# A change to a kernel

A Trainium2 kernel in raw Bass. Each change is traced through the code before it is run; then its result is given, and at the end why.

## The inputs

From the reference program:

~~~python
D_MODEL = 1024
BATCH = 1
SEQ = 128
DEPTH = 1
DEC_BATCH = 1
DEC_SEQ = 512
PAST_LEN = 256
GRID_W = 64
D_CONV = 512
CONV_K = 31
D_MLSTM = 512
N_HEADS = 4
HEAD_DIM = D_MLSTM // N_HEADS
CHUNK = 64
N_GROUPS = 4
EXPERTS_PER_GROUP = 4
N_EXPERTS = N_GROUPS * EXPERTS_PER_GROUP
TOP_K_IN_GROUP = 2
D_EXPERT = 256
N_ADA = 6
EPS = 1e-6
N_IN = 2 * D_CONV + 4 * D_MLSTM + 4 * N_HEADS + 2 * D_MODEL
kernel_name = 'hybrid_conv_mlstm_hmoe_diffusion_step'
_drawn_inputs = setup_inputs
def setup_inputs(seed: int = 0) -> dict:
    key = jax.random.key(seed)
    ks = jax.random.split(key, 32)
    nrm = lambda k, shape, s: jax.random.normal(k, shape, jnp.float32) * s
    D = D_MODEL
    f_bias = jnp.linspace(3.0, 6.0, N_HEADS, dtype=jnp.float32)
    gate_sel = jnp.array([0.0, 1.0], jnp.float32)[None, None, :, None]
    b_gates = nrm(ks[12], (DEPTH, 2, 2, N_HEADS), 0.1) + gate_sel * f_bias
    return {
        'x_prompt': nrm(ks[0], (BATCH, SEQ, D), 1.0),
        'x_sample': nrm(ks[1], (DEC_BATCH, DEC_SEQ, D), 1.0),
        'state_C': nrm(ks[2], (DEC_BATCH, DEPTH, 2, N_HEADS, HEAD_DIM, HEAD_DIM), 0.3),
        'state_n': nrm(ks[3], (DEC_BATCH, DEPTH, 2, N_HEADS, HEAD_DIM), 0.3),
        'state_m': nrm(ks[4], (DEC_BATCH, DEPTH, 2, N_HEADS), 0.5),
        'c': nrm(ks[5], (DEC_BATCH, D), 1.0),
        'c_ctx': nrm(ks[6], (D,), 1.0),
        'norm1_g': 1.0 + nrm(ks[7], (DEPTH, D), 0.05),
        'w_ada': nrm(ks[8], (DEPTH, D, N_ADA * D), 0.5 * D ** -0.5),
        'b_ada': nrm(ks[9], (DEPTH, N_ADA * D), 0.02),
        'w_in': nrm(ks[10], (DEPTH, D, N_IN), D ** -0.5),
        'b_in': nrm(ks[11], (DEPTH, N_IN), 0.02),
        'b_gates': b_gates,
        'w_dw': nrm(ks[13], (DEPTH, CONV_K, D_CONV), CONV_K ** -0.5),
        'b_dw': nrm(ks[14], (DEPTH, D_CONV), 0.02),
        'conv_ln_g': 1.0 + nrm(ks[15], (DEPTH, D_CONV), 0.05),
        'conv_ln_b': nrm(ks[16], (DEPTH, D_CONV), 0.02),
        'w_conv_out': nrm(ks[17], (DEPTH, D_CONV, D), D_CONV ** -0.5),
        'mlstm_hn_g': 1.0 + nrm(ks[18], (DEPTH, D_MLSTM), 0.05),
        'w_mlstm_out': nrm(ks[19], (DEPTH, D_MLSTM, D), D_MLSTM ** -0.5),
        'w_o': nrm(ks[20], (DEPTH, D, D), D ** -0.5),
        'norm2_g': 1.0 + nrm(ks[21], (DEPTH, D), 0.05),
        'w_rg': nrm(ks[22], (DEPTH, D, N_GROUPS), D ** -0.5),
        'b_rg': nrm(ks[23], (DEPTH, N_GROUPS), 0.01),
        'w_re': nrm(ks[24], (DEPTH, D, N_EXPERTS), D ** -0.5),
        'b_re': nrm(ks[25], (DEPTH, N_EXPERTS), 0.01),
        'w_e_gate': nrm(ks[26], (DEPTH, N_EXPERTS, D, D_EXPERT), D ** -0.5),
        'w_e_up': nrm(ks[27], (DEPTH, N_EXPERTS, D, D_EXPERT), D ** -0.5),
        'w_e_down': nrm(ks[28], (DEPTH, N_EXPERTS, D_EXPERT, D), D_EXPERT ** -0.5),
        'norm_final_g': 1.0 + nrm(ks[29], (D,), 0.05),
    }
def setup_inputs(seed=0):
    import zlib
    import numpy as np
    out = dict(_drawn_inputs(seed))
    spreads = {}
    factors = {'state_C': 8.0,
     'state_n': 8.0,
     'state_m': 8.0,
     'b_dw': 8.0,
     'conv_ln_g': 6.649,
     'conv_ln_b': 7.014,
     'mlstm_hn_g': 8.0,
     'norm2_g': 2.88,
     'b_rg': 8.0,
     'b_re': 7.197}
    for name, (base, spread) in spreads.items():
        noise = np.random.default_rng([zlib.crc32(name.encode()), seed]).standard_normal(out[name].shape)
        drawn = base * np.exp(spread * noise) if base else spread * noise
        out[name] = __import__('jax').numpy.asarray(drawn.astype(out[name].dtype))
    for name, factor in factors.items():
        out[name] = (out[name] * factor).astype(out[name].dtype)
    return out
~~~

## The kernel

This version passes the check below. Parts that the changes do not touch are left out, as marked.

~~~python
from contextlib import ExitStack
import concourse.bass as bass
from concourse import mybir
P = 128
D = 1024
KT = D // P
TP, TL = 128, 512
T = TP + TL
NT = T // P
HALF = T // 2
H, HD = 4, 128
DI = H * HD
# ... lines 13 to 21 left out
YW = UW - 2 * PADW
NE, GE, NG = 16, 4, 4
# ... lines 24 to 29 left out
NS = NB + NB % 2
FILL = (NS - NE) // 2
CH = 2048
RING = 4
NGRP, GRP = 4, 32
NRAW_ADA = 8
# ... lines 36 to 42 left out
MUL, ADD, SUB, MAX, MIN = ALU.mult, ALU.add, ALU.subtract, ALU.max, ALU.min
V_CTX, V_C, V_G1, V_BSH, V_BSC, V_BA, V_BGA, V_BQ, V_BK, V_BV, V_BO, V_BMA, V_BMB, V_BDW, V_LG, V_LB, V_HN, NV = (
    0, 8, 16, 24, 32, 40, 44, 48, 52, 56, 60, 64, 72, 80, 84, 88, 92, 96)
C_A, C_GA, C_Q, C_K, C_V, C_O, C_IF = 0, 512, 1024, 1536, 2048, 2560, 3072
# ... lines 47 to 71 left out
UNITS = units()
G0 = len(UNITS)
WCOL = {"a": C_A, "ga": C_GA, "q": C_Q, "k": C_K, "v": C_V, "o": C_O, "gma": C_MA, "gmb": C_MB}
ZKINDS = tuple(WCOL)
def psum_tiles():
    out, by_unit = [], []
    for kind, i in UNITS:
# ... lines 79 to 82 left out
            mine = [(kind, 2 * i), (kind, 2 * i + 1)]
            if kind == "v" and i == 0:
                mine = [("gate", 0)] + mine
# ... lines 86 to 92 stand in the diff
def halved(g):
    return sum(kind != "ada" for kind, _ in UNITS[:g + 1])
# ... lines 95 to 101 stand in the diff
def chunk_order(first):
    return [0, 1, 2, 3, 4] if first == 0 else [0, 4, 3, 2, 1]
def build(nc, a, out):
    top = ExitStack()
    block_stack = ExitStack()
    def sem(name):
        return top.enter_context(nc.semaphore(name))
    def keep(name, shape, dt=F32):
        return top.enter_context(nc.sbuf_tensor(name, shape, dt))
# ... lines 111 to 114 left out
    ident = keep("ident", [P, P])
    identb = keep("identb", [P, P], BF16)
    ones = keep("ones", [P, P])
    onesb = keep("onesb", [P, P], BF16)
    mask = keep("mask", [P, 2, P], BF16)
    vcol = keep("vcol", [P, NV])
    taps = keep("taps", [P, CK * CT])
    cs = keep("cs", [P, KT, GRP])
    pick = keep("pick", [P, GRP])
# ... lines 124 to 129 stand in the diff
    bqs = keep("bqs", [P, CT])
    lgs = keep("lgs", [P, CT])
    K = 1024
    spans = []
    def place(name, at, shape, dt=F32):
        with ExitStack() as s:
            if at:
                s.enter_context(nc.sbuf_tensor(f"gap_{name}", [P, int(at)], mybir.dt.uint8))
            t = s.enter_context(nc.sbuf_tensor(name, shape, dt))
        return t
    w_h = place("w_h", 138 * K, [P, RING, CH], F32R)
    w_l = place("w_l", 170 * K, [P, RING, CH], F32R)
    w_raw = place("w_raw", 170 * K, [P, RING, CH])
    w_more = place("w_more", 138 * K, [P, RING, CH])
    hh = place("hh", 0, [P, KT, T], F32R)
    hl = place("hl", 20 * K, [P, KT, T], F32R)
    qt = place("qt", 40 * K, [P, H, T])
    kt = place("kt", 50 * K, [P, H, T])
    ktok = place("ktok", 60 * K, [P, H, NT, HD])
    VT0 = 70 * K
    vtok = place("vtok", VT0, [P, H, NT, HD + 1])
    SG0 = 80 * K + 256
    sga = place("sga", SG0, [P, KT, T])
# ... lines 153 to 159 stand in the diff
    pt = place("pt", SM0 + 4352, [P, 2, P])
    kw = place("kw", SM0 + 5376, [P, 2, P])
    st = place("st", SM0 + 6400, [P, T])
    cn = place("cn", SM0 + 8960, [P, 2, HD + 1])
    inter = place("inter", SM0 + 8960 + 1056, [P, HD + 1])
    num = place("num", SM0 + 8960 + 1056 + 544, [P, NT, HD + 1])
    dn = place("dn", SM0 + 8960 + 1056 + 544 + 2592, [P, 3, NT])
    cn0 = place("cn0", SM0 + 13248, [P, 2, HD + 1])
    cout = place("cout", SM0 + 13248 + 1056, [P, HD + 1])
# ... lines 169 to 174 stand in the diff
    lsq = place("lsq", SM0 + 6144, [P, 2, YW])
    hsq = place("hsq", 50 * K, [P, H * NT, HD])
    hrs = place("hrs", SM0 + 12288, [P, 3, H * NT])
    junk = place("junk", SG0, [P, NT, D])
    x5 = place("x5", 40 * K, [P, NT, D])
# ... lines 180 to 182 left out
    wgh = place("wgh", 63 * K, [P, KT, P], F32R)
    wgl = place("wgl", 67 * K, [P, KT, P], F32R)
    xt = place("xt", SG0, [P, KT, T])
    sgt = place("sgt", 40 * K, [P, 2, T])
    at = place("at", 45 * K, [P, 2, T])
    vt = place("vt", SG0, [P, 2, T])
    gz = place("gz", SG0 + 5 * K, [P, 6, T])
# ... lines 190 to 246 left out
    psum = top.enter_context(nc.psum_tensor("psum", [P, 8, 512], F32))
    flat = psum[:, :, :].rearrange("p b n -> p (b n)")
    x_in = [sem(f"x_in{i}") for i in range(NT)]
    vec_in, gw_in, late_in = sem("vec_in"), sem("gw_in"), sem("late_in")
    c_in, lo_early = sem("c_in"), sem("lo_early")
    more_in = [sem(f"more_in{i}") for i in range(RING)]
    state_in = [sem(f"state_in{i}") for i in range(2)]
    raw_in = [sem(f"raw_in{i}") for i in range(RING)]
    consts = sem("consts")
    down_in = [sem(f"down_in{i}") for i in range(2)]
    hi_done = sem("hi_done")
# ... lines 258 to 260 left out
    z_done = sem("z_done")
    z_free = sem("z_free")
    act_step = sem("act_step")
    dve_step = sem("dve_step")
    pe_start, cols_done = sem("pe_start"), sem("cols_done")
    x_ss, x_inv, x_rstd, x_scaled = sem("x_ss"), sem("x_inv"), sem("x_rstd"), sem("x_scaled")
# ... lines 267 to 273 stand in the diff
    u_done = sem("u_done")
    turn_done, turn_free = sem("turn_done"), sem("turn_free")
# ... lines 276 to 287 left out
        sem(n) for n in ("hn_inv", "hn_rstd", "hn_scaled", "hn_pe", "hmt_done"))
    o_done = sem("o_done")
    conv_step, ln_pe, ln_cent, ln_sq, ln_inv, ln_rstd, ln_norm, ln_y = (
        sem(n) for n in ("conv_step", "ln_pe", "ln_cent", "ln_sq", "ln_inv", "ln_rstd", "ln_norm", "ln_y"))
# ... lines 292 to 301 left out
        sem(n) for n in ("h2_ss", "h2_inv", "h2_rstd", "h2_dve", "h2_pe", "h2_ev", "lg_done"))
# ... lines 303 to 310 left out
        sem(n) for n in ("gu_done", "sil_done", "act_done", "at_done", "a_hi", "a_lo"))
# ... lines 312 to 315 left out
        sem(n) for n in ("f_scaled", "f_both", "f_gated", "f_sum", "f_ss", "f_inv", "f_rstd", "f_out"))
# ... lines 317 to 337 left out
    def head_psum(h):
        at = (6, 4)[h % 2] * 512
# ... lines 340 to 380 left out
    def routing(dve, then):
# ... lines 382 to 399 left out
        then(dve.scalar_tensor_tensor(out=plane(10, GE), in0=plane(9, GE), scalar=NEG, in1=plane(7, GE), op0=MUL, op1=ADD))
# ... lines 401 to 412 left out
        incl, base, blk, place_in = r1[:, 10, 0:NE], r1[:, 10, NE:2 * NE], full(11), full(12)
# ... lines 414 to 420 left out
        then(dve.scalar_tensor_tensor(out=base, in0=base, scalar=float(NE - 1), in1=iota[:, 0:NE], op0=ADD, op1=SUB))
        wide = lambda ap: ap.unsqueeze(1).to_broadcast([P, NT, NE])
        then(dve.tensor_tensor(blk, q, wide(base), ADD))
        then(dve.scalar_tensor_tensor(out=blk, in0=q, scalar=0.0, in1=blk, op0=ALU.is_gt, op1=MUL))
        then(dve.tensor_tensor(blk, blk, wide(iota[:, 0:NE]), ADD))
        then(dve.scalar_tensor_tensor(out=place_in, in0=q, scalar=-float(CAP), in1=pos, op0=MUL, op1=ADD))
# ... lines 427 to 440 left out
        for i in range(2):
            ins = dve.tensor_tensor(ob[:, i, :, 1, :], obh[:, i, :, :], over(iota[:, 0:NT], NS), MUL)
# ... lines 443 to 445 left out
        then(dve.scalar_tensor_tensor(out=r1[:, 17, 0:NS], in0=r1[:, 16, NS:2 * NS], scalar=float(P), in1=r1[:, 16, 0:NS],
                                      op0=MUL, op1=ADD))
        dve.tensor_copy(slot_i[:, :], r1[:, 17, 0:NS]).then_inc(slots, 1)
        then(dve.scalar_tensor_tensor(out=pair_of(6), in0=pair_of(2), scalar=float(CAP), in1=pair_of(4), op0=MUL, op1=ADD))
# ... lines 450 to 476 left out
    def experts_pool(pool):
# ... lines 478 to 492 left out
        def body(j, ahead, last=False):
            for s in range(2):
# ... lines 495 to 500 left out
                pool.tensor_tensor(down_l[s][:, 0, :], down_raw[s][:, 0, :], down_h[:, s, :].bitcast(F32),
                                   SUB).then_inc(d_lo, 1)
# ... lines 503 to 514 left out
        for t in range(NT):
            for i, buf in enumerate((ya, yb)):
                pool.indirect_dma_start(out=buf[:, t, :], out_offset=None, in_=y_d,
                                        in_offset=bass.IndirectOffsetOnAxis(ap=row_i[:, t, i:i + 1], axis=0),
                                        bounds_check=NS * CAP - 1).then_inc(yg_in[t], 16)
# ... lines 520 to 525 stand in the diff
        for g in LOAD_ORDER:
            kind, i = UNITS[g]
            src = wsrc(kind, i)
            if RING <= g < NRAW_ADA:
                sp.dma_start(chunk(w_more, g % RING, src.shape[1]), src).then_inc(more_in[g % RING], 16)
                continue
# ... lines 532 to 537 stand in the diff
                             a["x_sample"][0, (n % (NT - 1)) * P:(n % (NT - 1) + 1) * P, :]).then_inc(y_st[n % 2], 16)
            if g >= NRAW_ADA + RING and UNITS[g - RING][0] == "ada":
                ada = UNITS[g - RING][1]
                sp.wait_ge(z_free, TILE_AT["ada", ada] + 1)
                for v in range(2):
                    sp.dma_start(mod_d[NGRP * v:NGRP * (v + 1), (ada - 8) * 256:(ada - 7) * 256],
                                 modrow[v:P:GRP, :]).then_inc(mod_st, 16)
        def gate_up(s, b, pick, first):
            for c, name in enumerate(("w_e_gate", "w_e_up")):
# ... lines 547 to 549 left out
                else:
                    sp.wait_ge(gu_done, b - 1)
                sp.dma_start(chunk(w_raw, slot, KT), pick(a[name], "(p k) n -> p k n")).then_inc(raw_in[slot], 16)
        def down_weights(s, b, pick, first):
            if not first:
                sp.wait_ge(e_used, b - 1)
            sp.dma_start(chunk(down_raw[s], 0, 2), pick(a["w_e_down"], "(k p) n -> p k n")).then_inc(down_in[s], 16)
# ... lines 557 to 561 left out
        def h2_store(t):
            sp.wait_ge(h2_dve, t + 1)
# ... lines 564 to 592 left out
    def _(pool):
# ... lines 594 to 612 left out
        pool.affine_select(out=mask[:, 1, :], in_=mask[:, 1, :], compare_op=ALU.is_ge, fill=NEG, base=0,
                           pattern=[[-1, P]], channel_multiplier=1).then_inc(consts, 1)
        for g in range(NRAW_ADA, LOW_BY_DVE[0]):
            if g == UNIT_AT["v", 0] - 1:
                pool.wait_ge(h_lo, KT)
                pool.memset(gz[0:64, 5, :], 1.0).then_inc(consts, 1)
                pool.wait_ge(consts, 15)
                pool.memset(gz[0:32, 5, 0:T:P], 0.0).then_inc(consts, 1)
                pool.memset(gz[32:64, 5, P - 1:T:P], 0.0).then_inc(consts, 1)
                pool.wait_ge(consts, 17)
            if UNITS[g][0] == "ada" or g in EARLY_LOW:
                continue
            pool.wait_ge(hi_done, halved(g))
            pool.tensor_tensor(w_l[:, g % RING, :], w_raw[:, g % RING, :], w_h[:, g % RING, :].bitcast(F32),
                               SUB).then_inc(lo_done, 1)
        experts_pool(pool)
    @block.tensor
    def _(pe):
        def turn(dst, src, n=P):
            return pe.transpose(dst, src, ident[0:n, 0:n])
        pe.wait_ge(consts, 2)
        pe.wait_ge(c_in, 32)
        turn(psum[:, 7, 128:144], vrow[0:16, :], 16).then_inc(pe_start, 1)
        pe.wait_ge(cs_done, 1)
        def turn_vectors():
# ... lines 638 to 643 stand in the diff
                n = 2 * t + q
# ... lines 645 to 663 stand in the diff
                pe.wait_ge(h_lo, k + 1)
                for x, (w, r) in enumerate(((wh(k), hh), (wh(k), hl), (wl(k), hh))):
                    for q in range(2):
                        mm = pe.matmul(psum[:, p + q, 0:HALF], w, r[:, k, q * HALF:(q + 1) * HALF],
                                       start=(k == 0 and x == 0), stop=(k == KT - 1 and x == 2))
                if hook:
                    hook(k)
# ... lines 671 to 676 stand in the diff
            if n:
                pe.wait_ge(turn_free, n)
            src = vt[:, h % 2, :] if kind == "v" else kt[:, h, :]
            for t in range(NT):
                mm = turn(flat[:, 4 * 512 + t * P:4 * 512 + (t + 1) * P], src[:, t * P:(t + 1) * P])
            mm.then_inc(turn_done, 1)
        def gates_turn():
            pe.wait_ge(gate_rows, 1)
            pe.wait_ge(turn_free, 2 * H)
# ... lines 686 to 688 left out
            for t in range(NT):
                turn(psum[:, 6, t * 64:(t + 1) * 64], gz[0:64, 3, t * P:(t + 1) * P], 64)
            for ci, (h, d) in enumerate(CHAINS):
                col = 64 + 32 * d + h
                mm = pe.matmul(psum[:, 7, ci * NT:(ci + 1) * NT], ident[64:128, col:col + 1].to_broadcast([64, P]),
                               gz[64:128, 4, (0 if d else P - 1):T:P], start=True, stop=True)
            mm.then_inc(gate_pe, 1)
        def exponents(ci):
# ... lines 697 to 706 stand in the diff
            if ci:
                pe.wait_ge(num_done, NT * ci)
# ... lines 709 to 750 left out
        def channel_sums(n):
            for c in range(CT):
                if n == 0:
                    pe.wait_ge(hmt_done, H)
                    pe.wait_ge(conv_step, CK * CT)
                    src = conv[:, accp(c), 0:YW]
                else:
                    pe.wait_ge(ln_sq, c + 1)
                    src = lsq[:, c % 2, :]
# ... lines 760 to 766 left out
        def low_ready(g):
            if g in LOW_BY_DVE:
                pe.wait_ge(lo_part, LOW_PARTS * (LOW_BY_DVE.index(g) + 1))
            elif g in EARLY_LOW:
                pe.wait_ge(lo_early, EARLY_LOW.index(g) + 1)
            elif g in LATE_LOW:
                pe.wait_ge(lo_late, LATE_LOW.index(g) + 1)
# ... lines 774 to 785 stand in the diff
                    rows = slice(GRP * (k % NGRP), GRP * (k % NGRP + 1))
                    mm = pe.matmul(psum[rows, p, 0:256], cs[:, k, :], raw[:, g % RING, k * 256:(k + 1) * 256],
                                   start=(k < NGRP), stop=(k >= KT - NGRP))
# ... lines 789 to 804 stand in the diff
            if kind == "v" and i == 0:
                pe.wait_ge(wg_lo, 4)
# ... lines 807 to 829 left out
        for half in range(2):
            g = UNIT_AT["wc", half]
            low_ready(g + 1)
            for m in range(4):
                for br in range(2):
# ... lines 835 to 841 left out
                    for k in range(4):
                        if half == 0 and m == 0:
                            pe.wait_ge(b_lo, 4 * br + k + 1)
                        cols = slice(k * 512 + m * P, k * 512 + (m + 1) * P)
# ... lines 846 to 859 left out
        def logits(t):
# ... lines 861 to 864 left out
            for k in range(KT):
                rows = slice(GRP * (k % NGRP), GRP * (k % NGRP + 1))
# ... lines 867 to 930 left out
        def down(s, b, first=False):
# ... lines 932 to 937 left out
            for q in range(2):
                cols = lambda w, j: w[:, j * D + q * 512:j * D + (q + 1) * 512]
# ... lines 940 to 944 left out
        def body(j, first, last):
            for s in range(2):
# ... lines 947 to 956 left out
                split_matmuls(pe, psum[:, s, :], [(xh[:, s, k, :], xl[:, s, k, :], both(wh, k), both(wl, k))
                                                  for k in range(KT)]).then_inc(gu_done, 1)
# ... lines 959 to 964 left out
    def _(act):
        def raw_hi(g):
            raw_landed(act, g)
# ... lines 968 to 974 stand in the diff
            act.dma_start(vrow[row:row + n, :], src.rearrange("(r p) -> r p", p=P)).then_inc(
                c_in if row in (V_CTX, V_C) else vec_in, 16)
        act.dma_start(drow[:, :], a["w_dw"][0].rearrange("k (c p) -> (k c) p", p=P)).then_inc(vec_in, 16)
        act.dma_start(wgr[:, :, :], a["w_in"][0, :, C_IF:C_MA].rearrange("(k p) n -> p k n", p=P)).then_inc(gw_in, 16)
# ... lines 979 to 981 left out
        for t in range(NT):
            act.wait_ge(x_in[t], 16)
            act.activation(junk[:, t, :], x5[:, t, :], ACT.Square, accum_out=rms[:, t:t + 1]).then_inc(x_ss, 1)
# ... lines 985 to 999 stand in the diff
                    act.activation(wgh[:, :, 64 * f + 32 * d:64 * f + 32 * d + H],
                                   wgr[:, :, 8 * d + 4 * f:8 * d + 4 * f + H], ACT.Copy).then_inc(wg_hi, 1)
        def input_turned(t):
            for q in range(2):
# ... lines 1004 to 1010 stand in the diff
                act.wait_ge(num_done, NT * (ci - 2) + 2)
            act.dma_start(cn0[:, ci % 2, 0:HD], a["state_C"][0, 0, d, h]).then_inc(state_in[ci % 2], 16)
            act.dma_start(cn0[:, ci % 2, HD:HD + 1], a["state_n"][0, 0, d, h].rearrange("(p o) -> p o", o=1)).then_inc(state_in[ci % 2], 16)
        def turned(kind, h):
            n = h if kind == "v" else H + h
            act.wait_ge(turn_done, n + 1)
            src = flat[:, 4 * 512:4 * 512 + T].rearrange("p (t n) -> p t n", t=NT)
            dst = vtok[:, h, :, 0:HD] if kind == "v" else ktok[:, h, :, :]
            act.activation(dst, src, ACT.Copy).then_inc(turn_free, 1)
        def gates():
            act.wait_ge(gate_abs, 1)
            act.activation(gz[0:64, 2, :], gz[0:64, 2, :], ACT.Exp, scale=-1.0).then_inc(act_step, 1)
            act.wait_ge(act_step, 1)
            act.activation(gz[0:64, 2, :], gz[0:64, 2, :], ACT.Ln, bias=1.0).then_inc(gate_ln, 1)
        def gates2():
            act.wait_ge(gate_max, 1)
            for d in range(2):
                act.dma_start(out["new_m"][0, 0, d].rearrange("(h o) -> h o", o=1),
                              mend[32 * d:32 * d + H, :]).then_inc(m_st, 16)
            act.activation(gz[64:128, 4, :], gz[0:64, 1, :], ACT.Exp)
            act.activation(gz[0:64, 3, :], gz[0:64, 3, :], ACT.Exp, scale=-1.0).then_inc(gate_rows, 1)
# ... lines 1032 to 1037 left out
        def high_part(g, part):
            cols = slice(part * (CH // 2), (part + 1) * (CH // 2))
# ... lines 1040 to 1049 left out
        def chain(ci):
# ... lines 1051 to 1053 left out
            def weights(i):
# ... lines 1055 to 1057 left out
                src = psum[:, 4, (c - 1) * P:c * P] if c else psum[:, 5, 0:P]
# ... lines 1059 to 1084 left out
        def evacuate(tile, kind, i):
# ... lines 1086 to 1098 left out
            if (kind, i) == ("gmb", 7):
                act.wait_ge(ln_y, CT)
                act.wait_ge(o_done, H)
                for c in range(CT):
                    act.wait_ge(h_free, c + 1)
                    act.activation(hh[:, c, 0:TP], conv[:, accp(c), 0:TP], ACT.Copy)
                    act.activation(hh[:, c, TP:T].rearrange("p (r w) -> p r w", w=GW), lat(accp(c), U1 - U0), ACT.Copy).then_inc(b_hi, 1)
                for h in range(H):
                    if CT + h < KT - 1:
                        act.wait_ge(h_free, CT + h + 1)
                    else:
                        act.wait_ge(z_done, tile + 1)
                    act.activation(hh[:, CT + h, :], hmt[:, h, :], ACT.Copy).then_inc(b_hi, 1)
            act.wait_ge(z_done, tile + 1)
            bias = lambda base: vcol[:, base + i:base + i + 1]
            def z(dst, func, base, **more):
                act.activation(halves(dst), pair(tile), func, bias=bias(base), **more).then_inc(z_free, 1)
            if kind == "ada":
                if 1 <= tile <= NRAW_ADA:
# ... lines 1118 to 1124 stand in the diff
                z(sgt[:, i % 2, :], ACT.Sigmoid, V_BGA)
            elif kind == "a":
                z(at[:, i % 2, :], ACT.Identity, V_BA)
            elif kind == "gate":
                act.wait_ge(h_lo, KT)
                act.wait_ge(gsum_done, 1)
                act.activation(halves(gz[0:64, 0, :]), pair(tile, slice(0, 64)), ACT.Identity, bias=gsum[:, 0:1])
                act.activation(halves(gz[0:64, 1, :]), pair(tile, slice(64, P)), ACT.Identity,
                               bias=gsum[:, 1:2]).then_inc(z_free, 1)
# ... lines 1134 to 1145 left out
            elif kind == "q":
                act.wait_ge(u_done, CT)
                act.activation(halves(qt[:, i, :]), pair(tile), ACT.Identity, bias=bqs[:, i:i + 1],
                               scale=QS).then_inc(z_free, 1)
# ... lines 1150 to 1154 left out
            elif kind == "o":
# ... lines 1156 to 1158 left out
                for h in ((), (0, 1), (2, 3), ())[i]:
                    act.wait_ge(hn_pe, h + 1)
                    act.activation(hmt[:, h, :], head_psum(h), ACT.Copy,
                                   scale=vcol[:, V_HN + h:V_HN + h + 1]).then_inc(hmt_done, 1)
                if i == 3:
                    act.activation(sga[:, :, :], sga[:, :, :], ACT.Sigmoid).then_inc(sga_done, 1)
            elif kind == "gmb":
                act.wait_ge(o_done, H)
# ... lines 1167 to 1173 left out
                if i == 3:
                    act.wait_ge(ln_inv, 1)
                    act.activation(lnr[:, :], lnr[:, :], ACT.Sqrt).then_inc(ln_rstd, 1)
                    for c in range(CT):
                        act.wait_ge(ln_norm, c + 1)
                        act.activation(conv[:, accp(c), 0:YW], conv[:, accp(c), 0:YW], ACT.Silu,
                                       bias=vcol[:, V_LB + c:V_LB + c + 1], scale=vcol[:, V_LG + c:V_LG + c + 1]).then_inc(ln_y, 1)
        for g, (kind, i) in enumerate(UNITS):
            if NRAW_ADA + 2 <= g + 2 < G0 and kind != "wm" and UNITS[g + 2][0] != "ada" and g + 2 not in LOW_BY_DVE:
                raw_hi(g + 2)
            for tile, k, n in TILES_OF[g]:
# ... lines 1185 to 1199 stand in the diff
                act.wait_ge(mrow_done, 1)
                act.dma_start(mod2_d.rearrange("v (p c) -> p v c", p=P), mrow[:, :, :]).then_inc(mod2_st, 16)
                act.wait_ge(mod2_st, 16)
                act.wait_ge(b_lo, 8)
                for j, dst in enumerate((bg1, bsh, bsc)):
# ... lines 1205 to 1208 left out
                act.dma_start(rb[:, 0:NG], a["b_rg"][0:1, :].to_broadcast([P, NG])).then_inc(late_in, 16)
                act.dma_start(rb[:, NG:20], a["b_re"][0:1, :].to_broadcast([P, NE])).then_inc(late_in, 16)
            if kind == "wc":
                for m in range(4 * i, 4 * i + 4):
                    act.wait_ge(m_sum, m + 1)
                    act.activation(mh[:, m, :], mrg[:, m % 2, 0, :], ACT.Copy).then_inc(m_hi, 1)
                if i == 1:
                    act.wait_ge(ab_done, 16)
                    for t in range(NT):
                        src = a["x_prompt"][0] if t == 0 else a["x_sample"][0, (t - 1) * P:t * P, :]
                        act.dma_start(x2[:, t, :], src).then_inc(x2_in, 16)
        def w_hi(s, j, c):
            if c == 2:
                act.wait_ge(down_in[s], 16 * j + 16)
                act.activation(down_h[:, s, :], down_raw[s][:, 0, :], ACT.Copy).then_inc(d_hi, 1)
# ... lines 1224 to 1243 left out
        for n in range(2):
            act.wait_ge(rt_x, n + 1)
            src = rexp[n]
# ... lines 1247 to 1314 left out
    def _(dve):
        steps = [0]
        def then(ins):
            steps[0] += 1
            ins.then_inc(dve_step, 1)
            dve.wait_ge(dve_step, steps[0])
        dve.memset(cs[:, :, :], 0.0).then_inc(zeroed, 1)
        dve.wait_ge(consts, 2)
        dve.tensor_reduce(pick[:, :], ident[:, :].rearrange("p (j v) -> p v j", j=NGRP), AX, ADD).then_inc(pick_done, 1)
# ... lines 1324 to 1332 left out
        for t in range(NT):
            dve.tensor_scalar(x5[:, t, :], x5[:, t, :], rms[:, 8 + t:9 + t], None, MUL).then_inc(x_scaled, 1)
        def early_low(n):
            g = EARLY_LOW[n]
            dve.wait_ge(hi_done, halved(g))
# ... lines 1338 to 1360 stand in the diff
        dve.wait_ge(wg_hi, 4)
        for d in range(2):
            for f in range(2):
                dst = slice(64 * f + 32 * d, 64 * f + 32 * d + H)
                dve.tensor_tensor(wgl[:, :, dst], wgr[:, :, 8 * d + 4 * f:8 * d + 4 * f + H],
                                  wgh[:, :, dst].bitcast(F32), SUB).then_inc(wg_lo, 1)
        def conv_input(c):
            dve.wait_ge(z_free, TILE_AT["a", c] + 1)
            dve.tensor_tensor(conv[:, c, U0:U0 + TP], at[:, c % 2, 0:TP], sgt[:, c % 2, 0:TP], MUL)
            dve.tensor_tensor(lat(c, U1), at[:, c % 2, TP:T].rearrange("p (r w) -> p r w", w=GW),
                              sgt[:, c % 2, TP:T].rearrange("p (r w) -> p r w", w=GW), MUL).then_inc(u_done, 1)
        taken, last_tap, left_psum = [0], [0] * CT, [0] * CT
        acc_psum = flat[:, 6 * 512:6 * 512 + YW]
        def conv_taps(*taps_of):
            for n in range(max(last - first for _, first, last in taps_of)):
                for c, first, last in taps_of:
# ... lines 1377 to 1379 left out
                    src = conv[:, c, k:k + YW]
# ... lines 1381 to 1383 left out
                    if k == 0:
                        if c:
                            dve.wait_ge(conv_step, left_psum[c - 1])
                        ins = dve.tensor_scalar(after, src, w, vcol[:, V_BDW + c:V_BDW + c + 1], MUL, ADD)
                    else:
                        dve.wait_ge(conv_step, last_tap[c])
                        ins = dve.scalar_tensor_tensor(out=after, in0=src, scalar=w, in1=before, op0=MUL, op1=ADD)
# ... lines 1391 to 1407 left out
        dve.wait_ge(z_free, TILE_AT["gate", 0] + 1)
# ... lines 1409 to 1413 left out
        dve.wait_ge(consts, 17)
        then(dve.scalar_tensor_tensor(out=gz[0:64, 1, :], in0=gz[0:64, 1, :], scalar=0.0, in1=gz[0:64, 2, :], op0=MIN,
                                      op1=SUB))
        fwd = lambda n, a0, a1: gz[0:32, n, a0:a1]
        bwd = lambda n, a0, a1: gz[32:64, n, a1 - 1:(a0 - 1 if a0 else None):-1]
        for dirn in (fwd, bwd):
            dve.tensor_tensor_scan(dirn(2, 0, T), dirn(5, 0, T), dirn(1, 0, T), 0.0, MUL, ADD)
            dve.tensor_tensor_scan(dirn(3, 0, TP), dirn(1, 0, TP), dirn(0, 0, TP), 0.0, ADD, MAX)
            start = m0[0:32, :] if dirn is fwd else m0[32:64, :]
            ins = dve.tensor_tensor_scan(dirn(3, TP, T), dirn(1, TP, T), dirn(0, TP, T), start, ADD, MAX)
# ... lines 1424 to 1437 stand in the diff
        turned = flat[:, 4 * 512:4 * 512 + T].rearrange("p (t n) -> p t n", t=NT)
        em = psum[:, 6, 0:NT * 64].rearrange("p (t n) -> p t n", t=NT)
        for d in range(2):
            cols = slice(4 * d, 4 * d + H)
            dve.tensor_copy(tokg[:, 0, :, cols], turned[:, :, 32 * d:32 * d + H])
            dve.tensor_copy(tokg[:, 1, :, cols], turned[:, :, 64 + 32 * d:64 + 32 * d + H])
# ... lines 1444 to 1451 left out
        def weigh(n):
# ... lines 1453 to 1459 left out
            ins = dve.tensor_tensor(pt[:, n % 2, :], st[:, c * P:(c + 1) * P], wt[:, n % 2, :], MUL)
            if i < NT - 1:
                ins = dve.tensor_scalar(kw[:, n % 2, :], ktok[:, h, c, :], wt[:, n % 2, last:last + 1], None, MUL)
            ins.then_inc(p_done, 1)
        def low_part(j, part):
            g = LOW_BY_DVE[j]
            cols = slice(part * (CH // LOW_PARTS), (part + 1) * (CH // LOW_PARTS))
# ... lines 1467 to 1472 left out
        for n in range(NSTEP):
# ... lines 1474 to 1492 left out
            else:
                dve.wait_ge(t_done, (NT - 1) * ci + i)
                ins = dve.tensor_tensor(num[:, c, :], psum[:, 6, 0:HD + 1], inter[:, :], ADD)
                if i < NT - 1:
                    before = cn0[:, ci % 2, :] if i == 1 else cn[:, i % 2, :]
                    ins = dve.scalar_tensor_tensor(out=cn[:, (i + 1) % 2, :], in0=before,
                                                   scalar=decay[:, ci, c:c + 1], in1=upd, op0=MUL, op1=ADD)
                ins.then_inc(num_done, 1)
            if i == NT - 1:
# ... lines 1502 to 1508 left out
                else:
                    for t in range(NT):
                        ins = dve.scalar_tensor_tensor(out=ktok[:, h, t, :], in0=num[:, t, 0:HD], scalar=dn[:, 2, t:t + 1],
# ... lines 1512 to 1535 left out
        two = lambda t: t.rearrange("p (q n) -> p q n", q=2)
# ... lines 1537 to 1592 left out
        def add_mixed(n):
            half, t = n // NT, n % NT
            v, cols = min(t, 1), slice(half * 512, (half + 1) * 512)
# ... lines 1596 to 1598 left out
            ins = dve.tensor_tensor(x2[:, t, cols], x2[:, t, cols], tmp[:, n % 2, :], ADD)
# ... lines 1600 to 1708 left out
~~~

## The check

Each version is built for the chip and then run in the instruction-level simulator with its race detector on. The run must end, and the outputs must be finite and agree with the reference within bounds. A version can fail by a data race, a semaphore race, a deadlock, NaN or inf, wrong values, a read of memory that it has not written, or a refusal by the build. The simulator fills memory that was never written with NaN and refuses most reads of bytes that still belong to an earlier tile.

## Change 1, to the kernel above

~~~diff
--- before.py
+++ after.py
@@ -86,7 +86,9 @@
         by_unit.append([(len(out) + n, *m) for n, m in enumerate(mine)])
         out += mine
     return out, by_unit
-INPUT_AT = {2: (0,), 3: (1, 2), 4: (3, 4)}
+INPUT_AT = {0: (0,), 1: (1, 2), 2: (3, 4)}
+SPLIT_H = {3: 0, 4: 1, 6: 2, 7: 3}
+FIRST = (NRAW_ADA, NRAW_ADA + 1)
 TILES, TILES_OF = psum_tiles()
 TILE_AT = {m: n for n, m in enumerate(TILES)}
 UNIT_AT = {m: n for n, m in enumerate(UNITS)}
@@ -95,7 +97,9 @@
 LOW_BY_DVE = tuple(UNIT_AT["gma", i] + 2 for i in range(4))
 LOW_PARTS = 4
 EARLY_LOW = (NRAW_ADA, NRAW_ADA + 1)
-LOAD_ORDER = (0, 1, 2, 3, 4, 5, 8, 6, 7) + tuple(range(9, G0))
+LOAD_ORDER = (0, 1, 2, 3, 4, 8, 5, 6, 7) + tuple(range(9, G0))
+def bank_of(tile):
+    return 2 * (tile % 2) + (4 if tile in FIRST else 0)
 def loads_of_slot(g):
     return g // RING + (g < RING)
 LATE_LOW = tuple(g for g in range(UNIT_AT["o", 0] + 1, G0) if UNITS[g][0] != "ada")
@@ -124,6 +128,7 @@
     modrow = keep("modrow", [P, 256])
     sh1 = keep("sh1", [P, KT, 2])
     sc1 = keep("sc1", [P, KT, 2])
+    mods = keep("mods", [P, NRAW_ADA, 4])
     gbias = keep("gbias", [64, 4])
     m0 = keep("m0", [64, 1])
     rms = keep("rms", [P, 32])
@@ -153,7 +158,7 @@
     CV0 = 100 * K + 256
     conv = place("conv", CV0, [P, 6, UW + 2])
     SM0 = 119 * K
-    rrow = place("rrow", SM0, [64, T])
+    rsplit = place("rsplit", SM0, [P, T], F32R)
     tokg = place("tokg", SM0 + 2560, [P, 3, NT, 8])
     decay = place("decay", SM0 + 3072, [P, 8, NT])
     wt = place("wt", SM0 + 3328, [P, 2, P])
@@ -169,6 +174,7 @@
     gsum = place("gsum", SM0 + 13248 + 1056 + 544, [64, 2])
     mprev = place("mprev", SM0 + 13248 + 1056 + 576, [64, NT])
     mend = place("mend", SM0 + 13248 + 1056 + 608, [64, 1])
+    stacked = place("stacked", SM0 + 15104, [P, 64], F32R)
     hf = place("hf", 134 * K, [P, NT, HD])
     lnm = place("lnm", SM0, [P, YW])
     lnr = place("lnr", SM0 + 3072, [P, YW])
@@ -267,7 +273,7 @@
     xt_turned, xt_free = sem("xt_turned"), sem("xt_free")
     zeroed, cs_done, pick_done = sem("zeroed"), sem("cs_done"), sem("pick_done")
     gate_in, wg_hi, wg_lo = sem("gate_in"), sem("wg_hi"), sem("wg_lo")
-    tiny_done = sem("tiny_done")
+    tiny_done, mods_in = sem("tiny_done"), sem("mods_in")
     mod_st = sem("mod_st")
     h_hi, h_lo = sem("h_hi"), sem("h_lo")
     h_mod = sem("h_mod")
@@ -520,6 +526,15 @@
     block = top.enter_context(nc.Block())
     @block.sync
     def _(sp):
+        def gate_inputs():
+            sp.wait_ge(consts, 6)
+            for d in range(2):
+                for f in range(2):
+                    rows = slice(32 * d, 32 * d + H)
+                    c = C_IF + 8 * d + 4 * f
+                    sp.dma_start(gbias[rows, 2 * f:2 * f + 1], a["b_in"][0, c:c + H].rearrange("(h o) -> h o", o=1)).then_inc(gate_in, 16)
+                    sp.dma_start(gbias[rows, 2 * f + 1:2 * f + 2], a["b_gates"][0, d, f].rearrange("(h o) -> h o", o=1)).then_inc(gate_in, 16)
+                sp.dma_start(m0[rows, :], a["state_m"][0, 0, d].rearrange("(h o) -> h o", o=1)).then_inc(gate_in, 16)
         for t in range(NT):
             src = a["x_prompt"][0] if t == 0 else a["x_sample"][0, (t - 1) * P:t * P, :]
             sp.dma_start(x5[:, t, :], src).then_inc(x_in[t], 16)
@@ -532,6 +547,8 @@
             if g >= NRAW_ADA:
                 chunk_used(sp, g - (NRAW_ADA if g < NRAW_ADA + RING else RING))
             sp.dma_start(chunk(w_raw, g % RING, src.shape[1]), src).then_inc(raw_in[g % RING], 16)
+            if g == NRAW_ADA + RING - 1:
+                gate_inputs()
             n = g - 2 * NRAW_ADA
             if 0 <= n < NS - NE:
                 sp.dma_start(y_d[(NE + n) * CAP:(NE + n + 1) * CAP, :],
@@ -638,6 +655,7 @@
             pe.wait_ge(vec_in, VEC_IN)
             turn(psum[:, 6, 128:128 + NV], vrow[:, :], NV)
             turn(psum[:, 6, 256:256 + CK * CT], drow[:, :], CK * CT).then_inc(pe_start, 1)
+            pe.wait_ge(pick_done, 1)
         def turn_input(t):
             pe.wait_ge(x_scaled, t + 1)
             for q in range(2):
@@ -645,19 +663,19 @@
                 if n >= 2:
                     pe.wait_ge(xt_free, n - 1)
                 for k in range(4):
-                    mm = turn(psum[:, 1 + 2 * (n % 2), k * P:(k + 1) * P], x5[:, t, (4 * q + k) * P:(4 * q + k + 1) * P])
+                    mm = turn(psum[:, 2 + n % 2, k * P:(k + 1) * P], x5[:, t, (4 * q + k) * P:(4 * q + k + 1) * P])
                 mm.then_inc(xt_turned, 1)
         def tiny(g):
             pe.wait_ge(z_free, g + 1)
             for j in range(2):
-                at = 4 * (g % 2) + 2 * j
-                mm = pe.matmul(psum[:, 4 + g // 2, at:at + 2], modrow[:, j * P:(j + 1) * P], pick[:, 0:2],
+                at = 256 + 2 * j
+                mm = pe.matmul(psum[:, g % 2, at:at + 2], modrow[:, j * P:(j + 1) * P], pick[:, 0:2],
                                start=True, stop=True)
             mm.then_inc(tiny_done, 1)
         def open_tile(tile):
-            if tile >= 2:
+            if tile >= 2 and tile - 2 not in FIRST:
                 pe.wait_ge(z_free, tile - 1)
-            return 2 * (tile % 2)
+            return bank_of(tile)
         def gemm(tile, wh, wl, hook=None):
             p = open_tile(tile)
             for k in range(KT):
@@ -671,6 +689,34 @@
                 if tile == len(TILES) - 1 and k < KT - 1:
                     mm.then_inc(h_free, 1)
             mm.then_inc(z_done, 1)
+        def first_high(k):
+            pe.wait_ge(h_lo, k + 1)
+            pe.wait_ge(hi_done, halved(NRAW_ADA))
+            for j, tile in enumerate(FIRST):
+                w = w_h[:, NRAW_ADA % RING, k * 256 + j * P:k * 256 + (j + 1) * P]
+                for r in (hh, hl):
+                    for q in range(2):
+                        pe.matmul(psum[:, bank_of(tile) + q, 0:HALF], w, r[:, k, q * HALF:(q + 1) * HALF],
+                                  start=(k == 0 and r is hh), stop=False)
+        def first_low(j, k):
+            w = w_l[:, NRAW_ADA % RING, k * 256 + j * P:k * 256 + (j + 1) * P]
+            for q in range(2):
+                mm = pe.matmul(psum[:, bank_of(FIRST[j]) + q, 0:HALF], w, hh[:, k, q * HALF:(q + 1) * HALF],
+                               start=False, stop=(k == KT - 1))
+            return mm
+        def first_tiles():
+            for k in range(3, KT - 2):
+                first_high(k)
+            pe.wait_ge(lo_early, 1)
+            for k in range(KT - 2):
+                for j in range(2):
+                    first_low(j, k)
+            for k in range(KT - 2, KT):
+                first_high(k)
+            for j in range(2):
+                for k in range(KT - 2, KT):
+                    mm = first_low(j, k)
+                mm.then_inc(z_done, 1)
         def turn_tokens(kind, h):
             pe.wait_ge(z_free, TILE_AT[kind, h] + 1)
             n = h if kind == "v" else H + h
@@ -697,10 +743,10 @@
             h, d = CHAINS[ci]
             if ci:
                 pe.wait_ge(w_done, NT * ci)
-            row = ident[0:64, 32 * d + h:32 * d + h + 1].to_broadcast([64, P])
-            pe.matmul(psum[:, 4, :], row, rrow[:, P:T], start=True, stop=False)
+            row = stacked[:, 32 * d + h:32 * d + h + 1].to_broadcast([P, P])
+            pe.matmul(psum[:, 4, :], row, rsplit[:, P:T], start=True, stop=False)
             pe.matmul(psum[:, 4, :], identb[:, :], mask[:, d:d + 1, :].to_broadcast([P, 4, P]), start=False, stop=True)
-            pe.matmul(psum[:, 5, 0:P], row, rrow[:, 0:P], start=True, stop=False)
+            pe.matmul(psum[:, 5, 0:P], row, rsplit[:, 0:P], start=True, stop=False)
             pe.matmul(psum[:, 5, 0:P], identb[:, :], mask[:, d, :], start=False, stop=True).then_inc(r_done, 1)
         def scores(ci):
             h, _ = CHAINS[ci]
@@ -774,12 +820,17 @@
             else:
                 pe.wait_ge(lo_done, halved(g) - len(EARLY_LOW))
         STEP_AT = (2, 3, 5, 6)
+        turn_vectors()
         for g, (kind, i) in enumerate(UNITS):
             if kind in ("wc", "wm", "wo"):
                 continue
             if kind == "ada":
                 tile = TILE_AT[kind, i]
                 p = open_tile(tile)
+                if g < NRAW_ADA:
+                    p = g % 2
+                    if g >= 2:
+                        pe.wait_ge(mods_in, g - 1)
                 raw_landed(pe, g)
                 raw = w_more if RING <= g < NRAW_ADA else w_raw
                 for k in range(KT):
@@ -789,16 +840,19 @@
                 mm.then_inc(z_done, 1)
                 if g >= NRAW_ADA:
                     continue
-                if g == 0:
-                    turn_vectors()
-                    pe.wait_ge(pick_done, 1)
-                else:
-                    tiny(g - 1)
                 for t in INPUT_AT.get(g, ()):
                     turn_input(t)
+                if g >= NRAW_ADA - 2:
+                    first_high(2 * (g - NRAW_ADA + 2))
+                tiny(g)
+                if g == NRAW_ADA - 2:
+                    first_high(1)
                 if g == NRAW_ADA - 1:
-                    tiny(g)
                     pe.wait_ge(xt_free, 2 * NT)
+                    pe.wait_ge(mods_in, NRAW_ADA)
+                continue
+            if g == NRAW_ADA:
+                first_tiles()
                 continue
             low_ready(g)
             hi, lo = w_h[:, g % RING, :], w_l[:, g % RING, :]
@@ -968,7 +1022,7 @@
             if g < NRAW_ADA + RING:
                 chunk_used(act, g - RING)
             act.activation(w_h[:, g % RING, :], w_raw[:, g % RING, :], ACT.Copy).then_inc(hi_done, 1)
-        pair = lambda tile, rows=slice(0, P): psum[rows, 2 * (tile % 2):2 * (tile % 2) + 2, 0:HALF]
+        pair = lambda tile, rows=slice(0, P): psum[rows, bank_of(tile):bank_of(tile) + 2, 0:HALF]
         halves = lambda ap: ap.rearrange("p (q n) -> p q n", q=2)
         for row, src in VROWS:
             n = src.shape[0] // P
@@ -985,15 +1039,7 @@
         act.wait_ge(cols_done, 1)
         act.wait_ge(x_inv, 1)
         act.activation(rms[:, 8:8 + NT], rms[:, 8:8 + NT], ACT.Sqrt).then_inc(x_rstd, 1)
-        def gate_inputs():
-            act.wait_ge(consts, 6)
-            for d in range(2):
-                for f in range(2):
-                    rows = slice(32 * d, 32 * d + H)
-                    c = C_IF + 8 * d + 4 * f
-                    act.dma_start(gbias[rows, 2 * f:2 * f + 1], a["b_in"][0, c:c + H].rearrange("(h o) -> h o", o=1)).then_inc(gate_in, 16)
-                    act.dma_start(gbias[rows, 2 * f + 1:2 * f + 2], a["b_gates"][0, d, f].rearrange("(h o) -> h o", o=1)).then_inc(gate_in, 16)
-                act.dma_start(m0[rows, :], a["state_m"][0, 0, d].rearrange("(h o) -> h o", o=1)).then_inc(gate_in, 16)
+        def gate_weights():
             act.wait_ge(gw_in, 16)
             for d in range(2):
                 for f in range(2):
@@ -1004,7 +1050,7 @@
                 n = 2 * t + q
                 act.wait_ge(xt_turned, n + 1)
                 act.activation(xt[:, 4 * q:4 * q + 4, t * P:(t + 1) * P],
-                               psum[:, 1 + 2 * (n % 2), :].rearrange("p (k n) -> p k n", k=4), ACT.Copy).then_inc(xt_free, 1)
+                               psum[:, 2 + n % 2, :].rearrange("p (k n) -> p k n", k=4), ACT.Copy).then_inc(xt_free, 1)
         def load_state(ci):
             h, d = CHAINS[ci]
             if ci >= 2:
@@ -1118,7 +1164,8 @@
                     act.wait_ge(tiny_done, tile)
                 if i > NRAW_ADA:
                     act.wait_ge(mod_st, 32 * (i - NRAW_ADA))
-                act.activation(modrow[:, :], psum[:, 2 * (tile % 2), 0:256], ACT.Copy).then_inc(z_free, 1)
+                src = psum[:, tile % 2 if tile < NRAW_ADA else bank_of(tile), 0:256]
+                act.activation(modrow[:, :], src, ACT.Copy).then_inc(z_free, 1)
             elif kind == "ga":
                 if i >= 2:
                     act.wait_ge(u_done, i - 1)
@@ -1185,15 +1232,18 @@
                 evacuate(tile, k, n)
             for t in INPUT_AT.get(g, ()):
                 input_turned(t)
-            if g == NRAW_ADA - 2:
+            if g < NRAW_ADA:
+                act.wait_ge(tiny_done, g + 1)
+                act.activation(mods[:, g, :], psum[:, g % 2, 256:260], ACT.Copy).then_inc(mods_in, 1)
+            if g == NRAW_ADA - 3:
                 raw_hi(EARLY_LOW[0])
-            if NRAW_ADA // 2 <= g < NRAW_ADA:
-                for k in range(2 * g - NRAW_ADA, 2 * g - NRAW_ADA + 2):
+            if g in SPLIT_H:
+                for k in range(2 * SPLIT_H[g], 2 * SPLIT_H[g] + 2):
                     act.wait_ge(h_mod, k + 1)
                     act.activation(hh[:, k, :], xt[:, k, :], ACT.Copy).then_inc(h_hi, 1)
             if g == NRAW_ADA - 1:
                 raw_hi(EARLY_LOW[1])
-                gate_inputs()
+                gate_weights()
             if kind == "wc":
                 raw_hi(g + 3)
             if (kind, i) == ("wc", 0):
@@ -1338,23 +1388,24 @@
             dve.tensor_tensor(w_l[:, g % RING, :], w_raw[:, g % RING, :], w_h[:, g % RING, :].bitcast(F32),
                               SUB).then_inc(lo_early, 1)
         dve.wait_ge(xt_free, 2 * NT)
-        for k in range(KT):
-            if k == KT - 2:
+        for i in range(KT // 2):
+            if i == 3:
                 early_low(0)
-            if k % 2 == 0:
-                i, ks = k // 2, slice(k, k + 2)
-                dve.wait_ge(tiny_done, 2 * i + 2)
-                vec = lambda base: vcol[:, base + k:base + k + 2].unsqueeze(2).to_broadcast([P, 2, 2])
-                mods = psum[:, 4 + i, 0:8].rearrange("p (m k v) -> p m k v", m=2, k=2)
-                dve.tensor_tensor(sh1[:, ks, :], mods[:, 0, :, :], vec(V_BSH), ADD)
-                then(dve.tensor_tensor(sc1[:, ks, :], mods[:, 1, :, :], vec(V_BSC), ADD))
-                then(dve.scalar_tensor_tensor(out=sc1[:, ks, :], in0=sc1[:, ks, :], scalar=1.0, in1=vec(V_G1),
-                                              op0=ADD, op1=MUL))
-            for v, cols in ((0, slice(0, TP)), (1, slice(TP, T))):
-                ins = dve.tensor_scalar(xt[:, k, cols], xt[:, k, cols], sc1[:, k, v:v + 1], sh1[:, k, v:v + 1], MUL, ADD)
-            ins.then_inc(h_mod, 1)
-            dve.wait_ge(h_hi, k + 1)
-            dve.tensor_tensor(hl[:, k, :], xt[:, k, :], hh[:, k, :].bitcast(F32), SUB).then_inc(h_lo, 1)
+            ks = slice(2 * i, 2 * i + 2)
+            dve.wait_ge(mods_in, 2 * i + 2)
+            vec = lambda base: vcol[:, base + 2 * i:base + 2 * i + 2].unsqueeze(2).to_broadcast([P, 2, 2])
+            two = lambda n: mods[:, n, :].rearrange("p (k v) -> p k v", k=2)
+            dve.tensor_tensor(sh1[:, ks, :], two(2 * i), vec(V_BSH), ADD)
+            then(dve.tensor_tensor(sc1[:, ks, :], two(2 * i + 1), vec(V_BSC), ADD))
+            then(dve.scalar_tensor_tensor(out=sc1[:, ks, :], in0=sc1[:, ks, :], scalar=1.0, in1=vec(V_G1),
+                                          op0=ADD, op1=MUL))
+            for k in range(2 * i, 2 * i + 2):
+                for v, cols in ((0, slice(0, TP)), (1, slice(TP, T))):
+                    ins = dve.tensor_scalar(xt[:, k, cols], xt[:, k, cols], sc1[:, k, v:v + 1], sh1[:, k, v:v + 1], MUL, ADD)
+                ins.then_inc(h_mod, 1)
+            for k in range(2 * i, 2 * i + 2):
+                dve.wait_ge(h_hi, k + 1)
+                dve.tensor_tensor(hl[:, k, :], xt[:, k, :], hh[:, k, :].bitcast(F32), SUB).then_inc(h_lo, 1)
         early_low(1)
         dve.wait_ge(gate_in, GATE_IN)
         dve.tensor_tensor(gsum[:, :], gbias[:, 0:4:2], gbias[:, 1:4:2], ADD).then_inc(gsum_done, 1)
@@ -1424,14 +1475,17 @@
         then(ins)
         dve.tensor_tensor(gz[0:64, 4, :], gz[0:64, 0, :], gz[0:64, 2, :], SUB)
         dve.memset(mprev[:, :], 0.0)
-        then(dve.tensor_tensor(rrow[:, :], gz[0:64, 2, :], gz[0:64, 3, :], SUB))
+        dve.tensor_tensor(stacked[:, :], ident[:, 0:64], ident[:, 64:P], ADD)
+        then(dve.tensor_tensor(gz[0:64, 5, :], gz[0:64, 2, :], gz[0:64, 3, :], SUB))
+        then(dve.tensor_copy(rsplit[0:64, :], gz[0:64, 5, :]))
+        dve.tensor_tensor(rsplit[64:P, :], gz[0:64, 5, :], rsplit[0:64, :].bitcast(F32), SUB)
         dve.tensor_copy(mprev[0:32, 1:2], m0[0:32, :])
         dve.tensor_copy(mprev[32:64, NT - 1:NT], m0[32:64, :])
         dve.tensor_copy(mprev[0:32, 2:NT], gz[0:32, 3, 2 * P - 1:T - P:P])
         dve.tensor_copy(mprev[32:64, 1:NT - 1], gz[32:64, 3, 2 * P:T:P])
         dve.tensor_copy(mend[0:32, :], gz[0:32, 3, P - 1:P])
         then(dve.tensor_copy(mend[32:64, :], gz[32:64, 3, 0:1]))
-        dve.tensor_tensor(gz[0:64, 1, :].rearrange("p (t n) -> p t n", t=NT), rrow[:, :].rearrange("p (t n) -> p t n", t=NT),
+        dve.tensor_tensor(gz[0:64, 1, :].rearrange("p (t n) -> p t n", t=NT), gz[0:64, 5, :].rearrange("p (t n) -> p t n", t=NT),
                           mprev[:, :].unsqueeze(2).to_broadcast([64, NT, P]), ADD).then_inc(gate_max, 1)
         conv_taps((3, 0, PSUM_TAPS[3]))
         dve.wait_ge(gate_pe, 1)
~~~

### Trace

1. Hunks in order.
- `INPUT_AT` moves to units 0, 1, 2. `SPLIT_H`, `FIRST = (8, 9)` and `bank_of` are new, and `LOAD_ORDER` puts 8 before 5.
- `mods` is a new kept tensor, 128 bytes per partition. `rrow` becomes `rsplit` `[P, T]` F32R, and `stacked` sits at `SM0 + 15104`. Semaphore `mods_in` is new.
- The gate DMAs move from ACT to SP after load 11.
- PE: input turns use banks 2 and 3. `tiny` uses columns 256:260 of bank `g % 2`. The two first tiles use banks 4 to 7 through `first_high`, `first_low` and `first_tiles`.
- `exponents` uses a 128-row F32R product.
- ACT copies `mods`, splits h at units 3, 4, 6, 7, and keeps `gate_weights` without the DMAs.
- DVE reads `mods` from SBUF and builds `stacked` and `rsplit`.

2. Space. `rsplit` takes 640 * 4 = 2560 bytes, ending at `SM0 + 2560` where `tokg` begins. `mend` ends at SM0 + 14916. `stacked` covers 15104 to 15360, and SM0 + 15360 = 134K, exactly where `hf` begins. The largest placed end is 170K + 32K = 202K. The printed kept tensors come to about 5.4 KB before `mods`. Growth is 128 bytes.

3. Load order. The sequence is 0, 1, 2, 3, 4, 8, 5, 6, 7, 9, 10, 11. Load 8 uses `w_raw` slot 0 and waits through `chunk_used(sp, 0)`, which needs only ada 0. Its landing count is 8 // 4 + 0 = 2, after load 0 counted 1. Loads 4 to 7 go to `w_more`. SP can stall before load 5, but PE needs nothing later than load 0 to release it.

4. Banks of the ada tiles. Is ada 2 allowed into bank 0 before the tiny result of ada 0 is read? PE waits `mods_in, g - 1` = 1 at g = 2, so `mods[:, 0]` has been copied. At g = 7 it waits for 6, covering unit 5. The tiny product uses `start=True` in a bank whose ada sum has been evacuated, by `pe.wait_ge(z_free, g + 1)`, so cleared bits harm nothing. ACT reads bank g % 2 while PE writes the other bank, banks 2 and 3 or banks 4 to 7.

5. Input turns. n = 0 and 1 take banks 2 and 3. n = 2 waits `xt_free` 1, and n = 9 waits 8. ACT reads `2 + n % 2`, the same bank. At g = 0 PE issues ada 0, turn 0, then tiny 0. ACT evacuates 0, takes the turns, then waits `tiny_done` 1. At g = 1, n = 4 waits `xt_free` 3, which ACT gives after evacuating tile 1, whose `z_done` precedes the turns. No cycle appears. All ten turns are finished by unit 2.

6. h split, by hand. DVE waits `xt_free` 10, then `mods_in` 2, giving `h_mod` 1 and 2. ACT copies them at g = 3, so `h_lo` reaches 2. Pair 1 needs `mods_in` 4, given at g = 3, and ACT splits it at g = 4. Pair 2 needs 6, given at g = 5, and it is split at g = 6 after `tiny_done` 7. PE at g = 6 wants `h_lo` 1 and `hi_done` 1 before tiny 6. `raw_hi(8)` is issued at ACT g = 5, so this is met. At g = 7 PE wants `h_lo` 3, met by pair 1. `first_tiles` wants up to 6, then `lo_early` 1 from `early_low(0)` at i = 3, which waits only `hi_done` 1. Pair 3 needs `mods_in` 8, and PE gives tiny 7 before `first_tiles`. No deadlock.

7. `w_h` slot 0 shares bytes with `w_more` slot 0. `raw_hi(8)` calls `chunk_used(act, 4)`, and it runs after ACT has evacuated tile 5, so ada 4 has completed. `raw_hi(9)` at g = 7 follows ada 5 likewise.

8. Coverage of the first tiles. `first_high` runs k = 0, 1, 2, then 3 to 5, then 6 and 7. `first_low` runs 0 to 5, then 6 and 7. Each of the three products occurs once per k. The start flag falls only at k = 0 with `hh`, once per bank. Tiny matmuls between them go to banks 0 and 1 and cannot clear banks 4 to 7. Each tile gives one `z_done`, tile 8 first, and `pair` reads 4:6 and 6:8.

9. Following tiles. Tile 10 goes to banks 0 and 1 without a `z_free` wait. Their last readers are the `mods` copies of 6 and 7, closed by `pe.wait_ge(mods_in, NRAW_ADA)`. Tile 11 takes banks 2 and 3, closed by `pe.wait_ge(xt_free, 2 * NT)`. Tile 12 waits `z_free` 11. DVE taps reach banks 6 and 7 only after a conv input with an `a` tile. The unit order is left out, but `sgt` must precede `at`, so tile 9 has been freed.

10. Values of mods. The old layout had m = g % 2 and k = j. `two(2 * i)` is shift and `two(2 * i + 1)` is scale, each as (k, v). Identical. The `then` calls order `sh1` and `sc1` before use.

11. rsplit. Partition p of `stacked` has its one at column p mod 64, so column c picks rows c and 64 + c, high plus low. `then(dve.tensor_copy(rsplit[0:64, :], ...))` completes before the subtraction reads it. Both SBUF inputs start at partition 0. The F32R output dtype suits a matmul operand, and the low part restores the precision. `gz[..., 5]` was last read by the scans, ended by `then(ins)`. PE follows through `gate_max` and `gate_rows`, both later than the writes.

12. The removed ACT wait. `act.wait_ge(consts, 6)` went away with the DMAs, and `gate_weights` waits only `gw_in`. Does some zero fill of `wgh` lose its order against ACT's copies? The filler's lines are left out. If Pool fills it within the first six counts, ACT writes with no printed edge to it. `wgl` is still covered, since DVE waits `gate_in`, which follows SP's `consts` wait. If DVE fills `wgh` early, `h_mod` orders it for ACT. The printed lines do not settle this, so it remains the one open risk.

13. Gate DMAs on SP. Ten DMAs of 16 each are issued once as before, and DVE waits the same `GATE_IN`. SP reaches them after load 11, which needs only ada 3, while DVE asks for them after `early_low(1)`. No cycle.

14. Weighing. Banks, counts and arithmetic close. The riskiest new access is tile 10 into banks 0 and 1, closed by `pe.wait_ge(mods_in, NRAW_ADA)`. The lost `consts` wait before the `wgh` writes could be a data race if the unseen fill is on Pool; no printed line shows that fill. The forecast is a pass, with a data race as the main alternative.

Verdict before the run: it passes the check (chance of passing: 60 in 100).

### Result

The version failed with a data race.

~~~text
RaceCondition: Single-core race (core 0)
WRITE(wgh) without proper synchronization with prior op WRITE(wgh) which is Pool instruction #10, but this WRITE is only synchronized with Pool instructions through #7.
Prior Instruction I-406 :  PL Memset out=[dt.float32@wgh_set:[[1024, 128], [1, 1024]]] mode=Const constant=0  update:S[consts]++1
Current Instruction I-5050 : ACT Activation wait:S[gw_in]>=16 out=[dt.float32r@wgh_set:[[1024, 128], [128, 8], [1, 4]]] in=[dt.float32@wgr_set:[[128, 128], [16, 8], [1, 4]], 0, 1, 0] func=ActivationFunctionType.Copy  update:S[wg_hi]++1
~~~

## Trying a fix

Step 12 found this fault. The prior op is Pool instruction #10, I-406, a Memset of `wgh` counted on `consts`; the current op is the ACT copy I-5050, which waits only `gw_in` 16, while ACT is ordered with Pool through #7. The repair must restore `act.wait_ge(consts, 6)` on ACT before the copies.

~~~diff
--- before.py
+++ after.py
@@ -1041,4 +1041,5 @@
         act.activation(rms[:, 8:8 + NT], rms[:, 8:8 + NT], ACT.Sqrt).then_inc(x_rstd, 1)
         def gate_weights():
+            act.wait_ge(consts, 6)
             act.wait_ge(gw_in, 16)
             for d in range(2):
~~~

The restored wait is the one that stood before the same copies in the passing kernel, so it orders the `wgh` fill before ACT writes it. Pool reaches count 6 in its opening fills, and SP already waits for that count, so no deadlock should follow. No bytes or counts change. The main risk is a second fault in the new banks, `stacked`, `rsplit` or the moved gate loads that this race stopped the run from showing. Chance of passing: 77 in 100.

The patched version passed the check.

The pass confirms that a Pool wait ahead of ACT's `wgh` copies removes the race and that the moved gate loads hold beside it; the patched version was not run on a chip. This cures the fault and gives up no part of the change. "The repair must restore" is too strong: a wait on ACT for all of `gate_in` would also order the copies, since SP issues those DMAs after its own wait on `consts`. "In its opening fills" guesses at left-out Pool lines.

## Why change 1 failed

The architecture page of the Trainium skill gives the rule: engines run in parallel and synchronize only through semaphores. Before the change, one wait at the head of `gate_inputs()` ordered both the small DMAs and the `wgh` copies on ACT. Moved to SP, it no longer orders the `wgh` copies on ACT. On a chip a late fill would zero gate weights; ACT copies only after unit 7's work, so an overlap looks improbable.

The trace in hindsight. Step 12 found the place and the mechanism: "ACT writes with no printed edge to it". It then called the point unsettled, and step 14 forecast a pass on top of it, which gave an open risk too little weight.

Printed code spoke more strongly. ACT fills only `64 * f + 32 * d` to `+ H` for two values each of `d` and `f`, which is 16 of the 128 columns of each k slice. Zeros in the rest therefore pointed to an earlier fill, since the gate tile would otherwise take unwritten columns. The removed wait stood in one function with the copies, and `consts` is incremented by Pool in every printed place. Together these made a Pool fill ordered by that wait the leading reading, while the DVE fill considered in step 12 had no printed support.

Step 13 checked the moved DMAs for cycles and counts. That says nothing about what the wait had protected for ACT.

To carry over. When a block that begins with a wait moves to another engine, list every later access on the old engine that the wait also ordered. A partial write to a buffer whose remaining columns must be zero points to an earlier fill that needs that order.
